# A change to a kernel

A Trainium2 kernel in Tile. Each change is traced through the code before it is run; then its result is given, and at the end why.

## The inputs

From the reference program:

~~~python
D_MODEL = 1024
BATCH = 1
SEQ = 256
DEPTH = 2
N_EVEN = (DEPTH + 1) // 2
N_ODD = DEPTH // 2
D_FF = 2816
N_MOD = 9
EPS = 1e-6
ATT_HEADS = 4
ATT_QK_DIM = 64
ATT_V_DIM = 2 * ATT_QK_DIM
QK_COLS = ATT_HEADS * 2 * ATT_QK_DIM
ATT_WIDTH = ATT_HEADS * ATT_V_DIM
Q_BLOCK = 128
POOL_WINDOWS = (2, 4, 8, 16)
POOL_GROUPS = len(POOL_WINDOWS)
POOL_WIDTH = D_MODEL // 2
POOL_GROUP_DIM = POOL_WIDTH // POOL_GROUPS
AB_IN_WIDTH = 2 * QK_COLS + ATT_WIDTH + POOL_WIDTH
MIX_WIDTH = ATT_WIDTH + POOL_WIDTH
CONV_WIDTH = D_MODEL
CONV_K = 3
DEPTH_2 = 1
ROPE_THETA = 500000.0
NORM_EPS = 1e-6
MLA_HEADS = 8
MLA_NOPE = 64
MLA_ROPE = 32
MLA_V = 64
KV_LORA = 4 * MLA_V
Q_LORA = 3 * KV_LORA
ATTN_Q_BLOCK = 128
MOBA_HEADS = 8
MOBA_HD = 64
MOBA_ROT = MOBA_HD // 4
MOBA_BLOCK = 256
MOBA_TOPK = 3
MOBA_Q_CHUNK = 32
N_GROUPS = 4
EXPERTS_PER_GROUP = 8
N_EXPERTS = N_GROUPS * EXPERTS_PER_GROUP
EXPERT_TOPK = 2
EXPERT_FF = 256
EXPERT_BLOCK = 256
IN_WIDTH = sum(IN_SPLITS)
def setup_inputs(seed=0):
    out = dict(first_inputs(seed))
    for name, value in second_inputs(seed + 1).items():
        if name != "x":
            out[name + "_2"] = value
    return out
def setup_inputs(seed=0):
    import zlib
    import numpy as np
    out = dict(_drawn_inputs(seed))
    spreads = {}
    factors = {'qk_norm_g': 3.026,
     'lambda_q1': 8.0,
     'attn_norm_2': 8.0,
     'q_norm_2': 8.0,
     'kv_norm_2': 8.0,
     'ffn_norm_2': 4.344,
     'b_router_group_2': 7.728,
     'b_router_expert_2': 8.0,
     'final_norm_2': 2.805}
    for name, (base, spread) in spreads.items():
        noise = np.random.default_rng([zlib.crc32(name.encode()), seed]).standard_normal(out[name].shape)
        drawn = base * np.exp(spread * noise) if base else spread * noise
        out[name] = jnp.asarray(drawn.astype(out[name].dtype))
    for name, factor in factors.items():
        out[name] = (out[name] * factor).astype(out[name].dtype)
    return out
~~~

## The kernel

This version passes the check below. Parts that the changes do not touch are left out, as marked.

~~~python
import itertools
from contextlib import ExitStack
import concourse.bass as bass
import concourse.tile as tile
from concourse import mybir
F32 = mybir.dt.float32
F32R = mybir.dt.float32r
BF16 = mybir.dt.bfloat16
I32 = mybir.dt.int32
AF = mybir.ActivationFunctionType
ALU = mybir.AluOpType
AX = mybir.AxisListType
PSUM = bass.MemoryType.PSUM
P = 128
D = 1024
T = 256
NF = 11
EPS = 1e-6
NRAW = 2
NW = 2
CAP = 32
NEG = -1.0e30
BIG = 64.0
VEC = {}
# ... lines 25 to 28 left out
    VEC[_n] = (_o, _w)
    _o += _w
NVEC = _o
CST = {}
# ... lines 33 to 36 left out
NCST = _o
class K:
    def __init__(self, tc, A, out, dbg=None):
        self.tc, self.nc, self.A, self.out, self.dbg = tc, tc.nc, A, out, dbg or {}
        self.last_dma = self.mark = None
        self.ring = self.wring = self.acc_rest = None
        self.cut = 1024
        self.turns, self.turn = {}, 0
        self.pre = []
    def debug(self, name, t):
        if name in self.dbg:
            self.nc.sync.dma_start(self.dbg[name], t)
    def build(self):
        with ExitStack() as ctx:
            tc = self.tc
            e = ctx.enter_context
            self.cp = e(tc.tile_pool(name="cp", bufs=1))
            self.raw = e(tc.tile_pool(name="raw", bufs=NRAW))
            self.wp = e(tc.tile_pool(name="wp", bufs=NW))
            self.rp = e(tc.tile_pool(name="rp", bufs=1))
            self.m8p = e(tc.tile_pool(name="m8p", bufs=2))
            self.tp = e(tc.tile_pool(name="tp", bufs=8))
            self.sp = e(tc.tile_pool(name="sp", bufs=3))
            self.pacc = e(tc.tile_pool(name="pacc", bufs=2, space=PSUM))
            self.pgu = e(tc.tile_pool(name="pgu", bufs=3, space=PSUM))
            self.pmi = e(tc.tile_pool(name="pmi", bufs=1, space=PSUM))
            self.body()
    def t1(self, dt=F32):
        return self.tp.tile([P, T], dt, tag="t1", name="t1", bufs=8)
    def t2(self, dt=F32):
        return self.tp.tile([P, 2 * T], dt, tag="t2", name="t2", bufs=4)
    def pp(self, dt=F32):
        return self.tp.tile([P, D], dt, tag="pp", name="pp", bufs=2)
    def m8(self, dt=F32, tag="m8"):
        t = self.m8p.tile([P, 8, T], dt, tag=tag, name="m8")
        return t[:, 0:4, :], t[:, 4:8, :]
    def gap_begin(self, a, b):
        nc = self.nc
        xa = self.rp.tile([P, 2, 8, T + 2], F32R, tag="xa", name="xa")
        aH, aL = xa[:, 0], xa[:, 1]
        nc.scalar.copy(aH[:, :, T:T + 1], b.unsqueeze(2))
        nc.vector.tensor_tensor(aH[:, :, T + 1:T + 2], b.unsqueeze(2), aH[:, :, T:T + 1].bitcast(F32), op=ALU.subtract)
        return {"a": a, "b": b, "aH": aH, "aL": aL}
    def gap_chunk(self, n, k):
        nc = self.nc
        g = n["a"][:, k:k + 1]
        nc.scalar.activation(n["aH"][:, k, :T], self.xT[:, k, :], AF.Copy, scale=g)
        nc.vector.scalar_tensor_tensor(n["aL"][:, k, :T], self.xT[:, k, :], g, n["aH"][:, k, :T].bitcast(F32),
                                       op0=ALU.mult, op1=ALU.subtract)
    def gap_pair(self, src0, src1, n, parts=1):
        if "rb" not in n:
            steps = self.gap_rows(n)
            return self.pair(src0, src1, n["aH"], n["aL"], T + 2, lambda k: k in (0, 3, 5, 7) and next(steps, None))
        if "h" not in n:
            n["h"], n["todo"] = self.h_tiles(), iter(range(8))
        def chunk(k):
            k = next(n["todo"]) if k % parts == 0 else None
            if k is not None:
                self.h_chunk(k, n["h"], n["rb"], n["a"], n["b"], True)
        return self.pair(src0, src1, n["aH"], n["aL"], T + 2, chunk, False)
    def gap_rows(self, n):
        yield
        ev = self.stat_rows(n["stat"])
        yield
        r = self.rsqrt(self.stat_cols(*ev)[:, :2], D)
        yield
        ps = self.bcast(r)
        n["rb"] = self.tp.tile([P, T], F32, tag="rb", name="rb", bufs=1)
        self.nc.scalar.copy(n["rb"], ps[:, :T])
        yield
# ... lines 107 to 119 left out
    def gap_fin(self, n, ps):
        nc = self.nc
        col = self.small(1, tag="gc")
        nc.vector.tensor_reduce(col, ps[:, T:T + 2], AX.X, ALU.add)
        t = self.t1()
        nc.vector.tensor_tensor(t, ps[:, :T], n["rb"], op=ALU.mult)
        return t, col
    def a4(self, dt=F32):
        return self.tp.tile([P, 4, T], dt, tag="a4", name="a4", bufs=2)
    def small(self, w, dt=F32, tag="s"):
        return self.sp.tile([P, w], dt, tag=f"{tag}{w}", name=f"sm{w}")
    def acc2(self):
        self.acc_rest = None
        return self.pacc.tile([P, 2, 512], F32, tag="acc", name="acc")
    def acc(self):
        if self.acc_rest is not None:
            t, self.acc_rest = self.acc_rest, None
            return t
        t = self.acc2()
        self.acc_rest = t[:, 1]
        return t[:, 0]
    def gu(self):
        return self.pgu.tile([P, 512], F32, tag="gu", name="gu")
    def mi(self):
        return self.pmi.tile([P, 512], F32, tag="mi", name="mi")
    def set_ring(self, raw, wsp):
        self.ring, self.wring = raw, wsp
    def oldest(self, kinds):
        seen, best = {}, None
        for k in kinds:
            q = k if isinstance(k, str) else k[0]
            n = seen[q] = seen.get(q, -1) + 1
            t = self.turns.get((q, n), -1)
            if best is None or t < best[0]:
                best = t, (q, n), k
        self.turns[best[1]] = self.turn = self.turn + 1
        return best[2]
    def slot(self):
        kind = self.oldest(self.ring)
        return self.tile8(kind, "raw") if isinstance(kind, str) else kind[1]
    def tile8(self, kind, name):
        pool = {"raw": self.raw, "m8": self.m8p, "m8b": self.m8p, "wh": self.wp, "wl": self.wp, "u": self.tp}.get(kind, self.rp)
        return pool.tile([P, 2048], F32, tag=kind, name=name, **({"bufs": 1} if kind == "u" else {}))
    def load(self, src, n=2048):
        r = self.slot()
        src = src if isinstance(src, list) else [src]
        m = n // len(src)
        for i, s in enumerate(src):
            d = r[:, i * m:i * m + m]
            self.dma(d if len(s.shape) == 2 else d.rearrange("p (f d) -> p f d", f=s.shape[1]), s)
        return r
    def dma(self, dst, src):
        d = self.nc.sync.dma_start(dst, src)
        self.after(d, self.last_dma)
        self.last_dma = d
    def after(self, b, a):
        if a is not None:
            self.tc.add_manual_dep(b.ins, a.ins.name, mybir.DependencyInfo(
                mybir.DependencyClass.NoSync, mybir.DependencyReason.DATA), reason="order")
    def two(self, kind, dt, name):
        return self.rp.tile([P, 2, 8 * (T + 2) if kind == "xa" else 2048], dt, tag=kind, name=name)
    def both(self, kind, name):
        return self.two(kind, F32R, name).rearrange("p z (k t) -> p z k t", k=8)
    def split(self, src, nk, n):
        r = self.load(src, nk * n)
        kind = self.oldest(self.wring)
        if kind != "w":
            t = self.two(kind, F32R, "wx")
            wh, wl = t[:, 0, :2048], t[:, 1, :2048]
        else:
            wh = self.wp.tile([P, 2048], F32R, tag="wh", name="wh")
            wl = self.wp.tile([P, 2048], F32R, tag="wl", name="wl")
        w = nk * n
        for lo in range(0, w, self.cut):
            c = slice(lo, min(lo + self.cut, w))
            self.nc.scalar.copy(wh[:, c], r[:, c])
            self.nc.vector.tensor_tensor(wl[:, c], r[:, c], wh[:, c].bitcast(F32), op=ALU.subtract)
        v = lambda t: t[:, :w].rearrange("p (k n) -> p k n", k=nk)
        return v(wh), v(wl)
    def mm3(self, out, wh, wl, xh, xl, start, stop):
        mm = self.nc.tensor.matmul
        mm(out, wh, xh, start=start, stop=False, skip_group_check=True)
        mm(out, wh, xl, start=False, stop=False, skip_group_check=True)
        mm(out, wl, xh, start=False, stop=stop, skip_group_check=True)
    def mm2(self, out, wh, wl, x2, start, stop):
        mm = self.nc.tensor.matmul
        mm(out.rearrange("p (z t) -> p z t", z=2), wh, x2, start=start, stop=False, skip_group_check=True)
        mm(out[:, :T], wl, x2[:, 0], start=False, stop=stop, skip_group_check=True)
    def v(self, name, i=0, n=None):
        o, w = VEC[name]
        return self.vec[:, o + i:o + i + (w - i if n is None else n)]
    def k(self, name, i=0, n=None):
        o, w = CST[name]
        return self.cst[:, o + i:o + i + (w - i if n is None else n)]
    def mod_col(self, l, i):
        return self.sp.tile([P, 8], F32, tag=f"mod{i}", name="col", bufs=2)
    def bias(self, l, i):
        o = VEC["b_ada"][0] + (l * 9 + i) * 8
        return self.vec[:, o:o + 8]
    def rows_to_col(self, ps, l, i):
        ev = self.t1()
        self.nc.vector.tensor_copy(ev, ps[:, :T])
        return self.ev_to_col(ev, l, i)
    def ev_to_col(self, ev, l, i):
        nc = self.nc
        pt = self.gu()
        for h in range(2):
            nc.tensor.transpose(pt[:, h * P:h * P + P], ev[:, h * P:h * P + P], self.ident)
        col = self.mod_col(l, i)
        src = pt[:, :T].rearrange("p (h j z) -> p h j z", h=2, j=4)[:, :, :, 0]
        nc.vector.tensor_tensor(col.rearrange("p (j h) -> p h j", h=2), src, self.bias(l, i).rearrange("p (j h) -> p h j", h=2), op=ALU.add)
        return col
    def gemv_mm(self, l, i, ps):
        nc = self.nc
        for t in range(4):
            g = self.load(self.A["w_ada"][l * 9 + i - 2, t]).rearrange("p (k n) -> p k n", k=2)
            for kk in range(2):
                k = 2 * t + kk
                for j in range(4):
                    nc.tensor.matmul(ps[32 * j:32 * j + 32, :T], self.cpad[:, k, :], g[:, kk, T * j:T * j + T],
                                     start=(k == 0), stop=(k == 7), skip_group_check=True,
                                     tile_position=(0, 32 * j))
            yield
    def gemv_pieces(self, l, i, res):
        ps = self.gu()
        yield from self.gemv_mm(l, i, ps)
        res[(l, i)] = self.rows_to_col(ps, l, i)
    def gemv_steps(self, l, i, res):
        nc = self.nc
        acc = self.tile8("u", "gacc")[:, :D]
        for t in range(4):
            g = self.load(self.A["w_ada"][l * 9 + i - 2, t]).rearrange("p (k n) -> p k n", k=2)
            for kk in range(2):
                k = 2 * t + kk
                c = self.cpad[:, k, 0:1]
                if k == 0:
                    d = nc.vector.tensor_scalar(acc, g[:, kk, :], c, None, op0=ALU.mult)
                else:
                    d = nc.vector.scalar_tensor_tensor(acc, g[:, kk, :], c, acc, op0=ALU.mult, op1=ALU.add)
                self.after(d, self.mark)
            if t == 3:
                ps = self.gu()
                for j in range(4):
                    nc.tensor.matmul(ps[32 * j:32 * j + 32, :T], self.ones[:, :32], acc[:, T * j:T * j + T],
                                     start=True, stop=True, skip_group_check=True, tile_position=(0, 32 * j))
                ev = self.tp.tile([P, T], F32, tag="gev", name="gev", bufs=1)
                nc.vector.tensor_copy(ev, ps[:, :T])
                yield
                res[(l, i)] = self.ev_to_col(ev, l, i)
            else:
                yield
# ... lines 271 to 288 left out
    def scale_col(self, l, n, col):
        a = self.sp.tile([P, 8], F32, tag="acol", name="acol", bufs=4)
        self.nc.vector.scalar_tensor_tensor(a, col, 1.0, self.v("norm_g", (l * 3 + n) * 8, 8), op0=ALU.add, op1=ALU.mult)
        return a
    def sq_add(self, src, stat):
        if len(stat) == 3:
            self.sq_sum(stat, 0, 2)
        s = self.tp.tile([P, 512], F32, tag="sq", name="sq", bufs=3)
        self.nc.scalar.activation(s, src, AF.Square)
        stat.append(s)
    def sq_sum(self, stat, lo, hi):
        if lo == 0:
            self.st = self.mi()
        for n in range(lo, hi):
            j = n % 4
            self.nc.tensor.matmul(self.st[32 * j:32 * j + 32, :T], self.ones[:, :32], stat[n // 2][:, (n % 2) * T:(n % 2) * T + T],
                                  start=(n < 4), stop=True, skip_group_check=True, tile_position=(0, 32 * j))
    def stat_rows(self, stat):
        n = 2 * len(stat)
        self.sq_sum(stat, 2 if n > 6 else 0, n)
        rows = 32 * min(n, 4)
        ev = self.t1()
        self.nc.vector.tensor_copy(ev[:rows], self.st[:rows, :T])
        return ev, rows
    def stat_cols(self, ev, rows):
        cs = self.mi()
        for tt in range(2):
            self.nc.tensor.matmul(cs[:, tt:tt + 1], ev[:rows, tt * P:tt * P + P], self.k("first")[:rows],
                                  start=(tt == 0), stop=True, skip_group_check=True)
        return cs
    def col_sum(self, stat):
        return self.stat_cols(*self.stat_rows(stat))
    def rsqrt(self, st, n, w=2):
        nc = self.nc
        ms = self.small(w)
        nc.vector.tensor_scalar(ms, st, 1.0 / n, EPS, op0=ALU.mult, op1=ALU.add)
        r = self.small(w, tag="r")
        self.pow = nc.gpsimd.tensor_tensor(r, ms, self.mhalf[:, :w], op=ALU.pow)
        return r
    def bcast(self, rcol, ps=None):
        ps = self.mi() if ps is None else ps
        for tt in range(2):
            self.nc.tensor.transpose(ps[:, tt * P:tt * P + P], rcol[:, tt:tt + 1].to_broadcast([P, P]), self.ident)
        return ps
    def h_tiles(self):
        self.h2 = self.both("h", "h")
        return self.h2[:, 0], self.h2[:, 1]
    def rstd_rows(self, stat):
        return self.bcast(self.rsqrt(self.col_sum(stat)[:, :2], D))
    def h_chunk(self, k, h, rb, a, b, pool=False):
        nc = self.nc
        hH, hL = h
        t, f = self.t1(), self.t1()
        (nc.gpsimd if pool else nc.vector).tensor_tensor(t, self.xT[:, k, :], rb[:, :T], op=ALU.mult)
        if k % 2 == 0:
            nc.scalar.activation(hH[:, k, :], t, AF.Identity, bias=b[:, k:k + 1], scale=a[:, k:k + 1])
            nc.vector.tensor_scalar(f, t, a[:, k:k + 1], b[:, k:k + 1], op0=ALU.mult, op1=ALU.add)
        else:
            nc.scalar.activation(f, t, AF.Identity, bias=b[:, k:k + 1], scale=a[:, k:k + 1])
            nc.scalar.copy(hH[:, k, :], f)
        nc.vector.tensor_tensor(hL[:, k, :], f, hH[:, k, :].bitcast(F32), op=ALU.subtract)
    def split_act(self, src, oH, oL):
        nc = self.nc
        nc.scalar.copy(oH, src)
        return nc.vector.tensor_tensor(oL, src, oH.bitcast(F32), op=ALU.subtract)
    def add_res(self, d, srcs, g, stat, nxt=None):
        nc = self.nc
        for j in range(2):
            x = self.xT[:, 2 * d + j, :]
            if g is None:
                nc.vector.tensor_tensor(x, srcs[j], x, op=ALU.add)
            else:
                nc.vector.scalar_tensor_tensor(x, srcs[j], g[:, 2 * d + j:2 * d + j + 1], x, op0=ALU.mult, op1=ALU.add)
        self.sq_add(self.xT[:, 2 * d:2 * d + 2, :].rearrange("p a b -> p (a b)"), stat)
        if nxt is not None:
            for j in range(2):
                self.gap_chunk(nxt, 2 * d + j)
    def ffn(self, l, j, n, steps, count, done, ready=None):
        nc = self.nc
        points = iter([1] * 9 + [1, 0] * 3 + [0, 1] * 3 if count > 1 else [1, 0] * 7)
        parts = []
        ring = self.ring[:NRAW + 1]
        def advance():
            for _ in range(next(points, 0)):
                next(steps, None)
        for p in range(NF):
# ... lines 375 to 384 left out
            if gap or p == 0:
                if gap:
                    pss = self.gap_pair(g, u, n, 2)
                else:
                    pss = self.pair(g, u, *n["h"], T, lambda k: [ready(i) for i in {0: (0, 1, 2), 2: (3,)}.get(k, ())])
                    self.set_ring(ring, self.wring)
                for f in range(2):
                    s = self.t1()
                    if gap:
                        tg, cg = self.gap_fin(n, pss[f])
                        nc.scalar.activation(s, tg, AF.Silu, bias=cg[:, 0:1])
                        tu, cu = self.gap_fin(n, pss[2 + f])
                        nc.vector.scalar_tensor_tensor(a2[:, f], tu, cu[:, 0:1], s, op0=ALU.add, op1=ALU.mult)
                    else:
                        nc.scalar.activation(s, pss[f][:, :T], AF.Silu)
                        nc.vector.tensor_tensor(a2[:, f], s, pss[2 + f][:, :T], op=ALU.mult)
            else:
                first = p == (1 if ready else 3)
                if first:
                    xa = self.two("xa", F32, "raw")
                    self.turns[("xa0", 0)] = self.turns[("xa1", 0)] = self.turn
                    self.set_ring(ring + [("xa0", xa[:, 0, :2048]), ("xa1", xa[:, 1, :2048])], self.wring)
                if p >= 2:
                    self.cut = 2048
                w = self.split(g, 8, T), self.split(u, 8, T)
                for f in range(2):
                    ps = self.acc2()
                    c = slice(f * P, f * P + P)
                    for z, (wh, wl) in enumerate(w):
                        for k in range(8):
                            self.mm2(ps[:, z], wh[:, k, c], wl[:, k, c], self.h2[:, :, k, :], start=(k == 0), stop=(k == 7))
                    y = self.t2().rearrange("p (z t) -> p z t", z=2)
                    nc.scalar.copy(y, ps[:, :, T:])
                    nc.vector.tensor_tensor(y, y, ps[:, :, :T], op=ALU.add)
# ... lines 419 to 424 left out
                advance()
        stat, nxt, late = [], None, []
        pairs = [(p, min(p + 2, NF)) for p in range(0, NF, 2)]
        def residual(k, ps):
            x = self.xT[:, k, :]
            for z in range(2):
                nc.vector.scalar_tensor_tensor(x, ps[:, z * T:z * T + T], hg[:, k:k + 1], x, op0=ALU.mult, op1=ALU.add)
        def after(k):
            if nxt is not None:
                self.gap_chunk(nxt, k)
            if k % 2:
                self.sq_add(self.xT[:, k - 1:k + 1, :].rearrange("p a b -> p (a b)"), stat)
        for h in range(2):
            accs = [self.acc() if h == 0 or d > 1 else self.gu() for d in range(4)]
            todo = pairs if h == 0 else pairs[:3] + pairs[-1:] + pairs[3:-1]
            for i, (lo, hi) in enumerate(todo):
                m = 2 * (hi - lo)
                src = [self.A["ffn_wd"][l, j, p].rearrange("k (f d) -> k f d", f=2)[:, :, 512 * h:512 * h + 512] for p in range(lo, hi)]
                wh, wl = self.split(src, m, 512)
                for d in range(4):
                    c = slice(d * P, d * P + P)
                    for q in range(m):
                        self.mm2(accs[d], wh[:, q, c], wl[:, q, c], parts[lo + q // 2][:, q % 2],
                                 start=(i == q == 0), stop=(i == len(todo) - 1 and q == m - 1))
                    if late:
                        residual(*late.pop(0))
                if h == 1 and 0 < i < 5:
                    after(i - 1)
                advance()
            if h == 0:
                gate, nxt = done()
                self.set_ring(ring, self.wring)
                hg = self.sp.tile([P, 8], F32, tag="hg", name="hg", bufs=2)
                nc.vector.tensor_scalar(hg, gate, 0.5, None, op0=ALU.mult)
                residual(0, accs[0])
                residual(1, accs[1])
                late += [(2, accs[2]), (3, accs[3])]
            else:
                for _ in steps:
                    pass
                for d in range(4):
                    residual(4 + d, accs[d])
                    after(4 + d)
        self.cut = 1024
        if nxt is None:
            return {"stat": stat}
        nxt["stat"] = stat
        return nxt
    def proj_pieces(self, src, nk, cols, xH, xL, evac):
        wh, wl = self.split(src, nk, cols)
        ps = self.gu()
        for f in range(cols // P):
            for k in range(nk):
                self.mm3(ps[:, f * T:f * T + T], wh[:, k, f * P:f * P + P], wl[:, k, f * P:f * P + P],
                         xH[:, k, :], xL[:, k, :], start=(k == 0 and f == 0), stop=(k == nk - 1))
            if f == cols // P - 1:
                evac(ps)
            yield
    def proj(self, src, nk, cols, xH, xL):
        got = []
        for _ in self.proj_pieces(src, nk, cols, xH, xL, got.append):
            pass
        return got[0]
    def tok_pieces(self, src, nk, cols, xH, xL, evac):
        wh, wl = self.split(src, nk, cols)
        ps = self.gu()
        for tt in range(2):
            c = slice(tt * P, tt * P + P)
            for k in range(nk):
                self.mm3(ps[:, tt * cols:tt * cols + cols], xH[:, k, c], xL[:, k, c], wh[:, k, :], wl[:, k, :],
                         start=(k == 0 and tt == 0), stop=(k == nk - 1))
            if tt == 1:
                evac(ps)
            yield
    def proj_tok(self, src, nk, cols, xH, xL):
        got = []
        for _ in self.tok_pieces(src, nk, cols, xH, xL, got.append):
            pass
        return got[0]
    def outproj(self, name, nk, x, g, order=None, nxt=None, then=None):
        order = list(range(nk)) if order is None else order
        self.set_ring(self.ring, ["w"])
        stat = []
        for d in range(4):
# ... lines 509 to 525 left out
    def mixer0(self, n, filler, steps, res):
# ... lines 527 to 537 left out
        def stats(q):
            st = self.mi()
            for tt in range(2):
                for hd in range(4):
                    o = tt * 8 + hd * 2
                    nc.tensor.matmul(st[:, o:o + 2], q[:, hd, tt * P:tt * P + P], self.k("blk"),
                                     start=True, stop=True, skip_group_check=True)
            return self.rsqrt(st[:, 0:16], 64, 16)
        pss = self.gap_pair(A["w_in_ab"][2], A["w_in_ab"][3], n)
        self.set_ring(self.ring, ["w", "w", "xa"])
        hH, hL = n["h"]
        for i in range(4):
            t, c = self.gap_fin(n, pss[i])
# ... lines 551 to 555 left out
        def u_evac(i):
            def f(ps):
                nc.scalar.copy(uT[:, 2 * i:2 * i + 2, 16:], ps.rearrange("p (a b) -> p a b", a=2))
            return f
# ... lines 560 to 564 left out
        def v_evac(i):
            def f(ps):
                nc.scalar.copy(vt.rearrange("p (t a) b -> p t (a b)", t=2)[:, :, i * T:i * T + T],
                               ps.rearrange("p (t b) -> p t b", t=2))
            return f
# ... lines 570 to 595 left out
        def pool(g):
            cur = uT[:, g, :]
            for i in range(g + 1):
                s = 1 << i
                nx = self.t2()[:, :272]
                nc.gpsimd.memset(nx[:, 0:16], 0.0)
                nc.vector.tensor_tensor(nx[:, 16:], cur[:, 16:], cur[:, 16 - s:272 - s], op=ALU.add)
                cur = nx
            nc.vector.tensor_tensor(cur[:, 16:32], cur[:, 16:32], self.k("corr", g * 16, 16), op=ALU.mult)
            nc.vector.scalar_tensor_tensor(dT[:, g, :], cur[:, 16:], 1.0 / (2 << g), uT[:, g, 16:], op0=ALU.mult, op1=ALU.subtract)
        def pool_mm(g):
            ps = self.gu()
            nc.tensor.matmul(ps[:, :T], pw[:, g * P:g * P + P], dT[:, g, :], start=True, stop=True)
            sc = self.v("pool_scale", g, 1)
            nc.scalar.activation(mixH[:, 4 + g, :], ps[:, :T], AF.Copy, scale=sc)
            nc.vector.scalar_tensor_tensor(mixL[:, 4 + g, :], ps[:, :T], sc, mixH[:, 4 + g, :].bitcast(F32),
                                           op0=ALU.mult, op1=ALU.subtract)
        def pools(*gs):
            for g in gs:
                pool(g)
                pool_mm(g)
                yield
# ... lines 618 to 668 left out
        def chain(*gs):
            for g in gs:
                yield from g
        def ahead():
            self.set_ring(self.ring, ["w"])
            self.pre.append(self.split(A["w_out_ab"][0], 8, T))
            yield
# ... lines 676 to 683 left out
    def pipeline(heads, fill, n=1):
        live, todo = [], list(heads)
        while live or todo:
            if todo:
                live.append(todo.pop(0))
            live = [h for h in live if next(h, "end") != "end"]
            for _ in range(n):
                next(fill, None)
    def mixer1(self, n, steps):
        nc, A = self.nc, self.A
        o = VEC["conv_w"][0]
        for d in range(4):
# ... lines 696 to 718 left out
            for a in range(2):
                k = 2 * d + a
                w = [self.vec[:, o + j * 8 + k:o + j * 8 + k + 1] for j in range(3)]
                y = self.t1()
                nc.scalar.activation(y, vp[:, a, 0:T], AF.Copy, scale=w[0])
                nc.vector.scalar_tensor_tensor(y, vp[:, a, 1:T + 1], w[1], y, op0=ALU.mult, op1=ALU.add)
                nc.vector.scalar_tensor_tensor(y, vp[:, a, 2:T + 2], w[2], y, op0=ALU.mult, op1=ALU.add)
                ys.append(y)
            if d == 0:
                ps1 = self.gap_pair(A["w_in_c"][0], A["w_in_c"][5], n)
                hH, hL = n["h"]
                self.set_ring(self.ring, ["w", "w", "xa"])
                mix = self.both("mix", "mix")
                mixH, mixL = mix[:, 0], mix[:, 1]
# ... lines 733 to 735 left out
            else:
                pb = self.proj(A["w_in_c"][d], 8, T, hH, hL)
            for a in range(2):
                if d > 0:
# ... lines 740 to 745 left out
    def scores(self, sc, qs, ks):
        nc = self.nc
        for tt in range(2):
            n, o = P * (tt + 1), P * tt
            for z in range(2):
                nc.tensor.matmul(sc[z][:, o:o + n], qs[z][:, tt * P:tt * P + P], ks[z][:, :n],
                                 start=(tt == 0), stop=False, skip_group_check=True)
        for z in range(2):
            for tt in range(2):
                o = P * tt + P * tt
                nc.tensor.matmul(sc[z][:, o:o + P], self.identb, self.maskb, start=False, stop=True, skip_group_check=True)
    def attend(self, c, qs, ks, scol, sconst, vt, out):
# ... lines 758 to 768 left out
        else:
            v = lambda t: t.rearrange("p (z t) -> p z t", z=2)
            nc.vector.scalar_tensor_tensor(v(nm), v(mx), -1.0, scol.unsqueeze(1).to_broadcast([P, 2, 2]), op0=ALU.mult, op1=ALU.mult)
        sm = self.small(4, tag="sum")
        pb = self.pp()
        ri = self.small(4, tag="ri")
        for z in range(2):
            p = pb[:, 384 * z:384 * z + 384]
            for tt in range(2):
                i = 2 * z + tt
                nc.scalar.activation(p[:, part[tt]], sc[z][:, part[tt]], AF.Exp, bias=nm[:, i:i + 1],
                                     scale=sconst if scol is None else scol[:, tt:tt + 1], accum_out=sm[:, i:i + 1])
        for z in range(2):
            p = pb[:, 384 * z:384 * z + 384]
# ... lines 783 to 792 left out
            w = self.t2()
            nc.scalar.copy(w[:, :384], wt[:, :384])
            ws.append(w)
        yield
        po = self.mi()
        for i, (cols, r) in enumerate(((slice(0, T), slice(0, T)), (slice(P, T), slice(T, T + P)))):
            for z in range(2):
                hd = 2 * c + z
                nc.tensor.matmul(po[64 * z:64 * z + 64, cols], vt[:, i, hd * 64:hd * 64 + 64], ws[z][:, r],
                                 start=(i == 0), stop=(i == 1), skip_group_check=True)
        nc.scalar.copy(out[:, c, :], po[:, :T])
        yield
    def block2(self, stat):
        nc, A = self.nc, self.A
        hH, hL = self.h_tiles()
        o = VEC["attn_norm"][0]
        for k in range(8):
            g = self.vec[:, o + k:o + k + 1]
            nc.scalar.activation(hH[:, k, :], self.xT[:, k, :], AF.Copy, scale=g)
            nc.vector.scalar_tensor_tensor(hL[:, k, :], self.xT[:, k, :], g, hH[:, k, :].bitcast(F32), op0=ALU.mult, op1=ALU.subtract)
        rope = self.slot()
        self.dma(rope[:, :1024], A["rope"])
        rt = self.a4()
        nc.gpsimd.tensor_copy(rt[:, 0:2, :].rearrange("p a b -> p (a b)"), rope[:, 0:512])
        rcol = self.rsqrt(self.col_sum(stat)[:, :2], D)
        pb = self.bcast(rcol)
        rb = self.tp.tile([P, T], F32, tag="rb", name="rb", bufs=1)
        nc.vector.tensor_copy(rb, pb[:, :T])
        for i in range(2):
            nc.vector.tensor_tensor(rt[:, 2 + i, :], rope[:, 512 + i * T:768 + i * T], rb, op=ALU.mult)
        cq = self.both("mix", "cq")
        cqH, cqL = cq[:, 0], cq[:, 1]
        def comp(i, norm, H, L, sq):
            ps = self.proj(A["w_in"][i], 8, T, hH, hL)
            for a in range(2):
                g = self.v(norm[0], norm[1] + a, 1)
                nc.scalar.activation(H[:, a, :], ps[:, a * T:a * T + T], AF.Copy, scale=g)
                nc.vector.scalar_tensor_tensor(L[:, a, :], ps[:, a * T:a * T + T], g, H[:, a, :].bitcast(F32), op0=ALU.mult, op1=ALU.subtract)
            self.sq_add(ps, sq)
        def comb(sq, n):
            st = self.col_sum(sq)
            ms = self.small(2)
            r2 = self.small(2, tag="r2")
            nc.vector.tensor_tensor(r2, rcol, rcol, op=ALU.mult)
            nc.vector.scalar_tensor_tensor(ms, st[:, :2], 1.0 / n, r2, op0=ALU.mult, op1=ALU.mult)
            nc.vector.tensor_scalar(ms, ms, EPS, None, op0=ALU.add)
            r = self.small(2, tag="r")
            nc.gpsimd.tensor_tensor(r, ms, self.mhalf[:, :2], op=ALU.pow)
            c = self.sp.tile([P, 2], F32, tag=f"comb{n}", name="comb", bufs=1)
            nc.vector.tensor_tensor(c, r, rcol, op=ALU.mult)
            return c
# ... lines 844 to 846 left out
        def moba(i):
            dst = qb if i < 2 else kb
            ps = self.proj(A["w_in"][4 + i], 8, T, hH, hL)
            x = self.t2()
            nc.scalar.copy(x, ps)
            for a in range(2):
                xa = x[:, a * T:a * T + T]
                s = self.t1()
                nc.vector.stream_shuffle(s, xa, m8)
                nc.gpsimd.tensor_tensor(xa, xa, rt[:, 2, :], op=ALU.mult)
                nc.vector.tensor_tensor(s, s, rt[:, 3, :], op=ALU.mult)
                nc.vector.tensor_tensor(dst[:, 2 * (i % 2) + a, :], xa, s, op=ALU.add)
        sq = []
        self.moe_slots()
# ... lines 861 to 871 left out
        wh, wl = self.split(A["w_in_kr"], 8, 32)
        ps = self.gu()
        for k in range(8):
            self.mm3(ps[0:32, :T], wh[:, k, :], wl[:, k, :], hH[:, k, :], hL[:, k, :], start=(k == 0), stop=(k == 7))
        x = self.t1()
        nc.vector.tensor_tensor(x[0:32], ps[0:32, :T], rb[0:32], op=ALU.mult)
# ... lines 878 to 881 left out
        krope = self.tp.tile([P, T], F32, tag="krope", name="krope", bufs=1)
        nc.gpsimd.tensor_tensor(krope[0:32], x[0:32], s[0:32], op=ALU.add)
        for i in range(2):
            ps = self.proj_tok(A["w_in"][8 + i], 8, T, hH, hL)
            for tt in range(2):
                nc.scalar.activation(vb[:, 2 * tt + i, :], ps[:, tt * T:tt * T + T], AF.Copy, scale=rcol[:, tt:tt + 1])
        self.moe_fetch(2)
        pk = self.bcast(combkv)
        rk = self.tp.tile([P, T], F32, tag="rk", name="rk", bufs=1)
# ... lines 891 to 934 left out
        def gate_evac(z, i, j):
            def f(pg):
                if z == 1 and j == 0:
                    gt.append(self.m8())
                nc.vector.tensor_tensor(gt[i][z][:, 2 * j:2 * j + 2, :], pg.rearrange("p (a b) -> p a b", a=2),
                                        rb.unsqueeze(1).to_broadcast([P, 2, T]), op=ALU.mult)
            return f
# ... lines 942 to 956 left out
        def parts(o):
            p = []
            for c in range(2):
                hi, lo = self.t2(F32R), self.t2(F32R)
                self.split_act(pair(o, 2 * c), hi, lo)
                p += [(hi[:, :T], lo[:, :T]), (hi[:, T:], lo[:, T:])]
            return p
# ... lines 964 to 1008 left out
    def keep_warm(self, n):
        ps = self.gu()
        for _ in range(n):
            self.nc.tensor.matmul(ps, self.identb, self.warm, start=True, stop=True)
    def first_index(self, val, mx, tmp, iota):
        nc = self.nc
        eq, c, oh = (tmp[:, i] for i in range(3))
        s = list(val.shape)
        nc.vector.tensor_tensor(eq, val, mx.to_broadcast(s), op=ALU.is_equal)
        nc.vector.scalar_tensor_tensor(c, eq, -BIG, iota, op0=ALU.mult, op1=ALU.add)
        ix = self.sp.tile(s[:2] + [1], F32, tag=f"ix{s[1]}", name="ix", bufs=2)
        nc.vector.tensor_reduce(ix, c, AX.X, ALU.min)
        nc.vector.tensor_tensor(oh, c, ix.to_broadcast(s), op=ALU.is_equal)
        return oh
    def moe_slots(self):
        self.kinds = (["u", "rawx", ("xa", 1), ("mix", 0), ("mix", 1)] + ["m8b"] * 2 + [("xa", 0), ("h", 0), ("h", 1)]
                      + ["raw"] * NRAW + ["wh", "wl"] * NW + ["m8"] * 2 + ["xT"])
        self.exq, self.exn = {}, 0
        self.ext = {"xa": self.two("xa", F32, "o")}
    def ex_tile(self, kind, name):
        if isinstance(kind, str):
            return self.tile8(kind, name)
        kind, z = kind
        if kind not in self.ext:
            self.ext[kind] = self.two(kind, F32, name)
        return self.ext[kind][:, z, :2048]
    def moe_begin(self):
        nc, A = self.nc, self.A
        self.wr = self.tp.tile([P, 8, 36], F32, tag="wr", name="wr", bufs=1)
        self.dma(self.wr.rearrange("p a b -> p (a b)"), A["w_router"])
        self.lg = None
        self.io1 = self.sp.tile([P, 32], F32, tag="io1", name="io1", bufs=1)
        nc.vector.tensor_scalar(self.io1, self.k("iota"), 1.0, None, op0=ALU.add)
    def moe_fetch(self, upto):
        A = self.A
        for n in range(self.exn, min(upto, 96)):
            g, i = divmod(n, 12)
            src = (A["w_exp_gate"][g, i] if i < 4 else A["w_exp_up"][g, i - 4] if i < 8
                   else A["w_exp_down"][g, (i - 8) % 2, (i - 8) // 2])
            t = self.ex_tile(self.kinds[n % len(self.kinds)], "ex")
            self.dma(t, src)
            self.exq[(g, i)] = t
            self.exn = n + 1
# ... lines 1052 to 1070 left out
    def moe(self, stat):
# ... lines 1072 to 1075 left out
        lgs = self.sp.tile([P, 72], F32, tag="lgs", name="lgs", bufs=1)
# ... lines 1077 to 1079 left out
        G = self.sp.tile([P, 2, 4], F32, tag="G", name="G", bufs=1)
        tmp = self.tp.tile([P, 8, 8, 8], F32, tag="sq", name="tmp", bufs=3)
# ... lines 1082 to 1086 left out
        st = lambda w, tag, b=1: self.sp.tile([P, 2, w], F32, tag=tag, name=tag, bufs=b)
# ... lines 1088 to 1090 left out
        goh = self.first_index(G, gm, self.sp.tile([P, 3, 2, 4], F32, tag="gt3", name="gt3", bufs=1), io[:, 0:4].unsqueeze(1).to_broadcast([P, 2, 4]))
# ... lines 1092 to 1097 left out
        s8 = lambda w, tag, dt=F32: self.sp.tile([P, 8, w], dt, tag=tag, name=tag, bufs=1)
# ... lines 1099 to 1119 left out
        rank, cnt = self.sp.tile([P, 8, 8], F32, tag="rank", name="rank", bufs=1), self.small(32, tag="cnt")
# ... lines 1121 to 1140 left out
        Wt, W = flat(W), self.sp.tile([P, 8, 8], F32, tag="Wg", name="Wg", bufs=1)
# ... lines 1142 to 1148 left out
        def prep(g):
            R = self.t2()
            R, SR = R[:, :T], R[:, T:]
            SW = self.t1()
# ... lines 1153 to 1160 left out
            def gather(*ks):
                ps = self.gu()
                for i, k in enumerate(ks):
                    for tt in range(2):
                        nc.tensor.matmul(ps[:, i * P:i * P + P], xtok[tt][:, k * P:k * P + P], SR[:, tt * P:tt * P + P],
                                         start=(tt == 0), stop=(tt == 1), skip_group_check=True)
                for i, k in enumerate(ks):
                    nc.scalar.activation(xg[:, k * P:k * P + P], ps[:, i * P:i * P + P], AF.Copy, scale=self.vec[:, ng + k:ng + k + 1])
            def weights():
                pt = self.mi()
                for tt in range(2):
                    nc.tensor.transpose(pt[:, tt * P:tt * P + P], SW[:, tt * P:tt * P + P], self.ident)
                swt = self.t1()
                nc.vector.tensor_copy(swt, pt[:, :T])
                return swt
            return xg, gather, weights
        nxt = prep(0)
        for g in range(8):
# ... lines 1179 to 1227 left out
            Y = [self.t2(), self.t2()]
# ... lines 1229 to 1234 left out
        ss = self.sp.tile([P, 2, 2], F32, tag="fs", name="ss", bufs=1)
# ... lines 1236 to 1243 left out
        for tt in range(2):
# ... lines 1245 to 1247 left out
            for h in range(2):
                z = zs[:, tt, h]
                if h == 0:
                    nc.scalar.activation(z, z, AF.Copy, scale=r)
                else:
                    nc.vector.tensor_scalar(z, z, r, None, op0=ALU.mult)
                nc.sync.dma_start(self.out[tt * P:tt * P + P, 512 * h:512 * h + 512], z)
    def overflow(self, mxi, rank, W, rcol, xtok, hn, w):
        nc, tc, A = self.nc, self.tc, self.A
        n = nc.values_load(mxi[0:1, 0:1], min_val=0, max_val=T, skip_runtime_bounds_check_because="a count of tokens")
        with tc.If(n > CAP):
            wov = self.sp.tile([P, 8, 8], F32, tag="wov", name="wov", bufs=1)
# ... lines 1260 to 1263 left out
            hn = hn.rearrange("p (a b) -> p a b", a=8)
            o = VEC["ffn_norm"][0]
            for k in range(8):
                px = self.gu()
                for tt in range(2):
                    nc.tensor.transpose(px[:, tt * P:tt * P + P], xtok[tt][:, k * P:k * P + P], self.ident)
                nc.vector.scalar_tensor_tensor(hn[:, k, :], px[:, :T], self.vec[:, o + k:o + k + 1], rb,
                                               op0=ALU.mult, op1=ALU.mult)
            w8 = w.rearrange("p (a b) -> p a b", a=8)
# ... lines 1273 to 1297 left out
    def body(self):
        nc, A = self.nc, self.A
        self.vec = self.cp.tile([P, NVEC], F32, name="vec")
        self.cst = self.cp.tile([P, NCST], F32, name="cst")
        nc.sync.dma_start(self.vec, A["vecs"])
        nc.sync.dma_start(self.cst, A["cst"])
        self.xT = self.rp.tile([P, 8, T], F32, tag="xT", name="xT")
        nc.sync.dma_start(self.xT.rearrange("p a b -> p (a b)"), A["x"])
        self.ident = self.k("ident")
        self.ones = self.cp.tile([P, P], F32, name="ones")
        nc.vector.memset(self.ones, 1.0)
        self.mhalf = self.cp.tile([P, 32], F32, name="mhalf")
        nc.vector.memset(self.mhalf, -0.5)
        bt = self.cp.tile([P, 4, P], BF16, name="bt")
# ... lines 1312 to 1315 left out
        self.cpad = self.cp.tile([P, 8, 32], F32, name="cpad")
        nc.vector.memset(self.cpad, 0.0)
        nc.scalar.activation(self.cpad[:, :, 0], self.v("c"), AF.Silu)
        raws = ["raw"] * NRAW + ["rawx"]
        ffn_ring = (raws + ["m8", "m8", "m8b", "m8b"], ["w", "w", "mix"])
        self.set_ring(*ffn_ring)
        stat = []
        for d in range(4):
            self.sq_add(self.xT[:, 2 * d:2 * d + 2, :].rearrange("p a b -> p (a b)"), stat)
        m = {(0, 0): self.mod_col(0, 0), (0, 1): self.mod_col(0, 1)}
        a0 = self.sp.tile([P, 8], F32, tag="acol", name="acol", bufs=4)
        rb = self.rstd_rows(stat)
        h = self.h_tiles()
        def ready(q):
            for i in (1, 0):
                self.first_cols(i, q, m[(0, i)])
            c = slice(2 * q, 2 * q + 2)
            nc.vector.scalar_tensor_tensor(a0[:, c], m[(0, 1)][:, c], 1.0, self.v("norm_g", 2 * q, 2), op0=ALU.add, op1=ALU.mult)
            for k in (2 * q, 2 * q + 1):
                self.h_chunk(k, h, rb, a0, m[(0, 0)])
        def steps(*ids):
            for i in ids:
                yield from self.gemv_steps(*i, m)
        plan = [[(0, 2), (0, 3), (0, 4), (0, 5)], [], [(0, 8), (1, 0), (1, 1), (1, 2)],
                [(1, 3), (1, 4), (1, 5), (1, 6)], [], [(1, 8)]]
        begin = lambda l, i: self.gap_begin(self.scale_col(l, i, m[(l, 3 * i + 1)]), m[(l, 3 * i)])
        def made(g, keys):
            while not all(k in m for k in keys):
                next(g, None)
            return m[keys[0]]
        n = {"h": h}
        for l in range(2):
            g = steps(*plan[3 * l])
            n = self.ffn(l, 0, n, g, len(plan[3 * l]), lambda: (made(g, [(l, 2), (l, 3), (l, 4)]), begin(l, 1)), ready if l == 0 else None)
            self.debug(f"x{l}a", self.xT)
            if l == 0:
                mh, ml = self.mixer0(n, [(0, 7)], self.gemv_pieces(0, 6, m), m)
            else:
                mh, ml = self.mixer1(n, self.gemv_pieces(1, 7, m))
            n = begin(l, 2)
            n["stat"] = self.outproj("w_out_c" if l else "w_out_ab", 8, lambda k: (mh[:, k, :], ml[:, k, :]), m[(l, 5)],
                                     None if l else [4, 5, 6, 7, 0, 1, 2, 3], n)
            self.debug(f"x{l}b", self.xT)
            self.set_ring(raws, ffn_ring[1])
            g = steps(*plan[3 * l + 2])
            n = self.ffn(l, 1, n, g, len(plan[3 * l + 2]),
                         lambda: (made(g, [(l, 8)] + [(1, 0), (1, 1)] * (1 - l)), None if l else begin(1, 0)))
            self.debug(f"x{l}c", self.xT)
        stat = n["stat"]
        self.set_ring(["raw"] * NRAW, ["w"])
        stat = self.block2(stat)
        self.debug("x2", self.xT)
        self.moe(stat)
def _layout(i):
    import numpy as np
    f = np.float32
    def kp(w):
        w = np.asarray(w)
        s = w.shape
        return np.swapaxes(w.reshape(s[:-2] + (s[-2] // P, P, s[-1])), -3, -2)
    def grans(w, n):
        w = kp(w)
        k = w.shape[1]
        return w.reshape(P, k, -1, n).transpose(2, 0, 1, 3).reshape(-1, P, k * n)
    def cols(v):
        v = np.asarray(v)
        return v.reshape(-1, P).T
# ... lines 1383 to 1416 left out
    o["w_exp_down"] = w.transpose(0, 2, 4, 3, 1, 5).reshape(8, 2, 2, P, 2048)
    vec = np.zeros((P, NVEC), f)
    def put(n, a):
        b, w = VEC[n]
        vec[:a.shape[0], b:b + w] = a
    put("c", cols(i["c"]))
    put("norm_g", cols(i["norm_g"]))
# ... lines 1424 to 1429 left out
    put("conv_w", cols(i["conv_w"]))
    put("attn_norm", cols(i["attn_norm_2"]))
    put("q_norm", cols(i["q_norm_2"]))
    put("kv_norm", cols(i["kv_norm_2"]))
# ... lines 1434 to 1436 left out
    put("br", np.broadcast_to(br, (P, 36)))
    o["vecs"] = vec
    cst = np.zeros((P, NCST), f)
    def putc(n, a):
        b, w = CST[n]
        cst[:, b:b + w] = a
# ... lines 1443 to 1452 left out
    def tables(rot):
        half = rot // 2
        inv = np.power(f(500000.0), -np.arange(half, dtype=f) / f(half)).astype(f)
        ang = np.arange(T, dtype=f)[:, None] * inv[None, :]
        return np.cos(ang).astype(f).T, np.sin(ang).astype(f).T
    c, s = tables(32)
    C1, S1 = np.tile(np.concatenate([c, c]), (4, 1)), np.tile(np.concatenate([-s, s]), (4, 1))
    c, s = tables(16)
    C2 = np.tile(np.concatenate([c, c, np.ones((48, T), f)]), (2, 1))
    S2 = np.tile(np.concatenate([-s, s, np.zeros((48, T), f)]), (2, 1))
    o["rope"] = np.concatenate([C1, S1, C2, S2], 1)
    return {k: np.ascontiguousarray(a) for k, a in o.items()}
def kernel(**inputs):
# ... lines 1466 to 1471 left out
    for name, a in _layout(inputs).items():
        arrays[f"in_{name}_dram"] = a
        A[name] = nc.dram_tensor(f"in_{name}_dram", a.shape, _mybir.dt.from_np(a.dtype), kind="ExternalInput").ap()
    out = nc.dram_tensor("out_0_dram", (T, D), F32, kind="ExternalOutput").ap()
# ... lines 1476 to 1480 left out
~~~

## The check

Each version is built for the chip and then run in the instruction-level simulator with its race detector on. The run must end, and the outputs must be finite and agree with the reference within bounds. A version can fail by a data race, a semaphore race, a deadlock, NaN or inf, wrong values, a read of memory that it has not written, or a refusal by the build. The simulator fills memory that was never written with NaN and refuses most reads of bytes that still belong to an earlier tile. Tile gives a tile its slot at its first write; tiles of one tag take their slots in the order in which the code first writes them, while other ready work may be reordered; a deadlock over slots is found when the kernel is built.

## Change 1, to the kernel above

~~~diff
--- before.py
+++ after.py
@@ -144,6 +144,10 @@
         return self.pmi.tile([P, 512], F32, tag="mi", name="mi")
     def set_ring(self, raw, wsp):
         self.ring, self.wring = raw, wsp
+    def spare(self, kind):
+        t = self.two(kind, F32, "raw")
+        self.turns[(kind + "0", 0)] = self.turns[(kind + "1", 0)] = self.turn
+        return [(kind + str(z), t[:, z, :2048]) for z in range(2)]
     def oldest(self, kinds):
         seen, best = {}, None
         for k in kinds:
@@ -401,9 +405,7 @@
             else:
                 first = p == (1 if ready else 3)
                 if first:
-                    xa = self.two("xa", F32, "raw")
-                    self.turns[("xa0", 0)] = self.turns[("xa1", 0)] = self.turn
-                    self.set_ring(ring + [("xa0", xa[:, 0, :2048]), ("xa1", xa[:, 1, :2048])], self.wring)
+                    self.set_ring(ring + self.spare("xa"), self.wring)
                 if p >= 2:
                     self.cut = 2048
                 w = self.split(g, 8, T), self.split(u, 8, T)
@@ -434,6 +436,10 @@
                 self.gap_chunk(nxt, k)
             if k % 2:
                 self.sq_add(self.xT[:, k - 1:k + 1, :].rearrange("p a b -> p (a b)"), stat)
+        if l == j == 1:
+            self.set_ring(ring, self.wring)
+        else:
+            self.set_ring(ring + self.spare("h"), self.wring)
         for h in range(2):
             accs = [self.acc() if h == 0 or d > 1 else self.gu() for d in range(4)]
             todo = pairs if h == 0 else pairs[:3] + pairs[-1:] + pairs[3:-1]
@@ -453,7 +459,6 @@
                 advance()
             if h == 0:
                 gate, nxt = done()
-                self.set_ring(ring, self.wring)
                 hg = self.sp.tile([P, 8], F32, tag="hg", name="hg", bufs=2)
                 nc.vector.tensor_scalar(hg, gate, 0.5, None, op0=ALU.mult)
                 residual(0, accs[0])
@@ -802,14 +807,9 @@
                                  start=(i == 0), stop=(i == 1), skip_group_check=True)
         nc.scalar.copy(out[:, c, :], po[:, :T])
         yield
-    def block2(self, stat):
+    def block2(self, stat, h):
         nc, A = self.nc, self.A
-        hH, hL = self.h_tiles()
-        o = VEC["attn_norm"][0]
-        for k in range(8):
-            g = self.vec[:, o + k:o + k + 1]
-            nc.scalar.activation(hH[:, k, :], self.xT[:, k, :], AF.Copy, scale=g)
-            nc.vector.scalar_tensor_tensor(hL[:, k, :], self.xT[:, k, :], g, hH[:, k, :].bitcast(F32), op0=ALU.mult, op1=ALU.subtract)
+        hH, hL = h
         rope = self.slot()
         self.dma(rope[:, :1024], A["rope"])
         rt = self.a4()
@@ -1338,6 +1338,9 @@
                 yield from self.gemv_steps(*i, m)
         plan = [[(0, 2), (0, 3), (0, 4), (0, 5)], [], [(0, 8), (1, 0), (1, 1), (1, 2)],
                 [(1, 3), (1, 4), (1, 5), (1, 6)], [], [(1, 8)]]
+        def last():
+            aH, aL = self.h_tiles()
+            return {"a": self.v("attn_norm"), "aH": aH, "aL": aL}
         begin = lambda l, i: self.gap_begin(self.scale_col(l, i, m[(l, 3 * i + 1)]), m[(l, 3 * i)])
         def made(g, keys):
             while not all(k in m for k in keys):
@@ -1359,11 +1362,11 @@
             self.set_ring(raws, ffn_ring[1])
             g = steps(*plan[3 * l + 2])
             n = self.ffn(l, 1, n, g, len(plan[3 * l + 2]),
-                         lambda: (made(g, [(l, 8)] + [(1, 0), (1, 1)] * (1 - l)), None if l else begin(1, 0)))
+                         lambda: (made(g, [(l, 8)] + [(1, 0), (1, 1)] * (1 - l)), last() if l else begin(1, 0)))
             self.debug(f"x{l}c", self.xT)
         stat = n["stat"]
         self.set_ring(["raw"] * NRAW, ["w"])
-        stat = self.block2(stat)
+        stat = self.block2(stat, (n["aH"], n["aL"]))
         self.debug("x2", self.xT)
         self.moe(stat)
 def _layout(i):
~~~

### Trace

1. The diff, hunk by hunk.
 - `spare(kind)`: allocates a two-half F32 tile under an `rp` tag (bufs=1), stamps two ring names with the present turn and returns two `[P, 2048]` views.
 - ffn, `first`: the inline xa code becomes `self.spare("xa")`.
 - ffn, before the down loop: ring becomes `ring` for l=j=1, otherwise `ring + self.spare("h")`; tag "h".
 - ffn, `if h == 0`: `self.set_ring(ring, self.wring)` is removed.
 - block2: takes `h` as an argument and loses the loop that filled it from `attn_norm`.
 - body: `last()` allocates h and returns it as `nxt` for the final ffn, and block2 receives `n["aH"], n["aL"]`.

2. The xa hunk. `self.two("xa", F32, "raw")`, both turns and both views are the same as before: `kind + str(z)` gives "xa0" and "xa1". The argument `ring + self.spare("xa")` is evaluated before `set_ring`. The allocation is identical, so this closes.

3. Shape and size of the h spare. `two("h", ...)` gives `[P, 2, 2048]`, the same bytes as `both("h", "h")`. Tag "h" already has one slot of that size, so SBUF does not grow. The views are F32, as `load` needs. Legal.

4. Is the ffn's own h still read when the spare is first written? Gate/up reads `self.h2[:, :, k, :]` through p=10. `spare("h")` comes after the p loop and the down loop reads only `parts` and the weights. Tile delays the spare's first DMA until the old h tile is released, and those readers need nothing from the down loads. Closes.

5. Does xa leave the ring before `done()` calls `gap_begin`, which allocates a new xa? Previously the deleted `set_ring` came after `done()`; now the ring before the down loop already lacks xa0 and xa1. The gemv generators call `self.load`, which reads `self.ring` at that moment, so they no longer pick xa either. Closes.

6. The final ffn. For l=j=1 the ring is `ring`, without h. `done()` calls `made(...)`, then `last()` allocates h. In `h == 1`, `after(k)` calls `gap_chunk(nxt, k)`, writing `aH[:, k, :T]` and `aL[:, k, :T]` with `T=256`, the whole width of h. The scalar is `n["a"][:, k:k+1]`; `put("attn_norm", cols(...))` has 8 columns, so k=0..7 is in range. k=0..3 come at i=1..4, k=4..7 in the closing loop, each after its `residual`: 0 and 1 right after `done()`, 2 and 3 from `late` during the first trip of h=1. The formulas equal the deleted ones: Copy with scale, then mult and subtract against hH. No rstd enters either form. `nxt["stat"] = stat` is set on return, so `n["stat"]` exists. Every byte of h is written before block2's projections. Closes.

7. Where does the ring with h0 and h1 end? The deleted line was the printed statement that returned the ring to `ring` in the down phase. With it gone, ffn(0,0) ends with `self.ring = [raw, raw, rawx, ("h0", ..), ("h1", ..)]`. The body then calls `mixer0` directly; its next printed ring reset is `self.set_ring(raws, ffn_ring[1])`, after `outproj`. Inside mixer0 the printed calls are `self.set_ring(self.ring, ["w", "w", "xa"])` and, in `ahead`, `self.set_ring(self.ring, ["w"])`; `outproj` does `self.set_ring(self.ring, ["w"])`. All three keep the raw ring. Lines 527-537 and other parts of mixer0 are not printed, so a reset there cannot be excluded; no printed line makes one.

8. Who else takes tag "h" during mixer0? The second `gap_pair` runs `n["h"], n["todo"] = self.h_tiles(), iter(range(8))`, and its chunks write hH and hL. `hH, hL = n["h"]` after the printed `gap_pair(A["w_in_ab"][2], A["w_in_ab"][3], n)` shows that the new h exists by then. With one buffer, its first write needs the slot of the spare, which is released only after all accessors of the spare.

9. Are there accessors of the spare after that point in the code? `oldest` picks the entry with the smallest turn among ("raw",0), ("raw",1), ("rawx",0), ("h0",0), ("h1",0). Each load stamps its choice, so once warm the five entries rotate: any five consecutive ring loads use h0 once and h1 once. AB_IN_WIDTH is 2*512+512+512 = 2048, eight granules of 256. Granules 2 and 3 belong to the printed gap_pair; if the earlier gap_pair takes two, four more remain for pieces through `split`. After them come `ahead`'s `w_out_ab` granule, the gemv pieces of (0,7) at four loads, and the rest of outproj. More than five loads follow, so h0 and h1 of the spare are written and read again.

10. Is that harmless, with the new h merely filled later? The release of the spare waits for a late load, for example a w_out granule, and for its reader: `self.nc.scalar.copy(wh[:, c], r[:, c])`. That copy writes a new wh tile; `wp` has two buffers, and tiles of one tag are first written in code order. The earlier wh tiles belong to projections whose matmuls read hH and hL, the new h. Those matmuls wait for `h_chunk`, which waits for the spare's release. Cycle: new h → spare's release → late copy → wh slot → projection matmul → new h. Reordering ready work does not break it, because none of the members becomes ready. The ordered DMA chain through `last_dma` adds no escape.

11. Could stale bytes be seen instead? Tile makes the release depend on all accessors of a tile, so the new tile does not take the slot early. The result is a slot deadlock rather than an overwritten h.

12. Other places with the same inherited ring. After ffn(0,1) the ring also holds h0 and h1. In ffn(1,0) the gap trips p=1 and p=2 use xa operands, and p=3 replaces the ring, so the wait there may still resolve; lines 375-384 are not printed. After ffn(1,0), mixer1 repeats step 9: `gap_pair` makes h, and `self.proj(A["w_in_c"][d], 8, T, hH, hL)` and outproj load through the same ring. These come after mixer0.

13. Weighing. The xa helper, the h spare inside ffn and the attn_norm move all close. The spare that stays in the ring past its replacement in mixer0 does not close on any printed line, and it is met first. The forecast is a slot deadlock found at build; the remaining doubt is an unprinted ring reset in mixer0.

Verdict before the run: it deadlocks (chance of passing: 10 in 100).

### Result

The version deadlocked.

~~~text
DeadlockException: Deadlock detected!
Tile h_2129 (needed by I-2151, InstActivation from kernel.py::348) is waiting for a slot of tag 'h' (without tag= or offset=, a tile's tag is its name) of pool 'rp' (bufs=1); all of that tag's slots are held by raw_1423.
Tile t1_2193 (needed by I-2195, InstTensorTensor from kernel.py::346) is waiting for a slot of tag 't1' (without tag= or offset=, a tile's tag is its name) of pool 'tp' (bufs=8); all of that tag's slots are held by t1_2148, t1_2149, t1_2158, t1_2166, t1_2167, t1_2176, t1_2184, t1_2185.
Tile wx_2690 (needed by I-2691, InstTensorCopy from kernel.py::199) is waiting for a slot of tag 'xa' of pool 'rp' (bufs=1); all of that tag's slots are held by wx_2329.
Tile wh_2794 (needed by I-2796, InstTensorCopy from kernel.py::199) is waiting for a slot of tag 'wh' (without tag= or offset=, a tile's tag is its name) of pool 'wp' (bufs=2); all of that tag's slots are held by wh_2484, wh_2576.
Tile raw_2873 (needed by I-2874, InstDMACopy from kernel.py::176) is waiting for a slot of tag 'raw' (without tag= or offset=, a tile's tag is its name) of pool 'raw' (bufs=2); all of that tag's slots are held by raw_2688, raw_2792.
If the tiles on a line above must be live at the same time, raise bufs= for their tag or give some of them another tag.
  line 1479, in kernel: with _tile.TileContext(nc) as tc:
~~~

## Trying a fix

Steps 7 to 10 found it. Tile h_2129, first written at line 348 in `h_chunk`, waits for the one slot of tag 'h' held by raw_1423, the spare still in the ring; wh_2794, behind wh_2484 and wh_2576, and raw_2873 are the waits further round the cycle.

~~~diff
--- before.py
+++ after.py
@@ -472,4 +472,5 @@
                     after(4 + d)
         self.cut = 1024
+        self.set_ring(ring, self.wring)
         if nxt is None:
             return {"stat": stat}
~~~

The ring drops h0 and h1 once the down loop and the remaining `steps` have issued their loads, so every accessor of the spare precedes the next h in code and needs nothing from it. The mixers and the next ffn start with the three raw entries, as before the change. No tile is added. A second fault could hide in the longer rotation inside the down loop or in the early h from `last()`, but both trace clean on printed lines. Chance of passing: 88 in 100.

The patched version passed the check.

The run confirms that returning the ring to its raw entries at the end of `ffn` lets the build finish and the check pass; the patched version was not run on a chip. The patch cures the fault for the check and adds no ordering of its own. In every `ffn` call but the last, which never took it, the spare still serves both halves of the down loop, so nothing of the change is given up. The line stands in `ffn`, so it also covers the later calls that step 12 names. The other hunks passed only together.

## Why change 1 failed

The rule that decides the case comes from the statement of the check and from the message: a one-slot tag is not given to a new tile while uses of the old one are still to come, and tiles of one tag are first written in code order.

Before the change no tile of tag "h" was in the ring at all. The spare of tag "xa" was, and `self.set_ring(ring, self.wring)` after `done()` took it out before the mixer began. The change deleted that line while it lent out a second one-slot tag.

On a chip. The build stops while the instructions are being ordered, so no program exists and nothing reaches a chip.

The trace in hindsight. Steps 7 to 10 decided it, and they hold. Step 9 left open how many granules the earlier `gap_pair` takes, and steps 7 and 9 rested on unprinted mixer0 lines; the deadlock settles the doubt about an unseen ring reset. Step 10 followed only the wh chain, while the message also shows waits on "t1", "xa" and "raw".

To carry over. When a change lends a single-slot tag to a load ring, find the line that takes it out of the ring and the first write of the next tile of that tag. A load that still picks the old tile after that write in the code makes the new tile wait for that load and its reader, and the build deadlocks if either of them needs the new tile in turn. A deleted ring reset may have been what kept such loads away.
